# A change to a kernel

A Trainium2 kernel in raw Bass. Each change is traced through the code before it is run; then its result is given, and at the end why.

## The inputs

From the reference program:

~~~python
D_MODEL = 2048
BATCH = 1
SEQ = 256
DEPTH = 1
DEC_BATCH = 8
DEC_SEQ = 4
PAST_LEN = 256
PAGE_SIZE = 128
GDN_HEADS = 8
GDN_DK = 128
GDN_DV = 128
GDN_CONV = 4
GDN_CHUNK = 64
GDN_QK_W = GDN_HEADS * GDN_DK
GDN_V_W = GDN_HEADS * GDN_DV
DSA_HEADS = 8
DSA_KV_HEADS = 2
DSA_HEAD_DIM = 128
IDX_HEADS = 8
IDX_DIM = 64
IDX_SCALE = IDX_HEADS ** -0.5 * IDX_DIM ** -0.5
DSA_TOPK = 256
Q_BLOCK = 128
ROPE_THETA = 500000.0
ROPE_FRACTION = 4
D_FF = 5632
FFN_CONV = 3
NORM_EPS = 1e-6
kernel_name = "hybrid_gdn_dsa_convffn_decode_step"
~~~

The reference program's inputs, by name, type and shape:

~~~text
x_prompt: float32 [1, 256, 2048]
x_sample: float32 [8, 4, 2048]
c_prompt: float32 [1, 2048]
c_sample: float32 [8, 2048]
cache_k: float32 [1, 20, 128, 2, 128]
cache_v: float32 [1, 20, 128, 2, 128]
cache_idx_k: float32 [1, 20, 128, 64]
page_table: int32 [8, 2]
state_gdn: float32 [1, 8, 8, 128, 128]
state_gdn_conv: float32 [1, 8, 3, 3072]
state_ffn_conv: float32 [1, 8, 2, 11264]
w_ada: float32 [1, 2048, 12288]
b_ada: float32 [1, 12288]
g_norm1: float32 [1, 2048]
w_in: float32 [1, 2048, 10328]
w_gdn_conv: float32 [1, 4, 3072]
a_log: float32 [1, 8]
dt_bias: float32 [1, 8]
g_gdn_norm: float32 [1, 128]
w_gdn_out: float32 [1, 1024, 2048]
w_dsa_out: float32 [1, 1024, 2048]
w_o: float32 [1, 2048, 2048]
g_norm2: float32 [1, 2048]
w_up: float32 [1, 2048, 11264]
w_ffn_conv: float32 [1, 3, 11264]
b_ffn_conv: float32 [1, 11264]
w_down: float32 [1, 5632, 2048]
g_final: float32 [2048]
~~~

## The kernel

This version passes the check below. Parts that the changes do not touch are left out, as marked.

~~~python
from contextlib import ExitStack
import numpy as np
import concourse.bass as bass
from concourse import mybir
P = 128
D_MODEL, SEQ, DB, TS = 2048, 256, 8, 4
PAGE, PAST, NPOOL = 128, 256, 20
H, DK, CONV = 8, 128, 4
QH, KV, HD = 8, 2, 128
IH, ID = 8, 64
D_FF, FCONV = 5632, 3
ROPE_THETA, EPS = 500000.0, 1e-6
NS = DB * TS
N = SEQ + NS
NC = 1 + DB
NCP = NC + NC % 2
# ... lines 17 to 24 stand in the diff
NCH = FT // FC
HB = 4
LV = 7
# ... lines 28 to 42 left out
PHASES = [("ada1", 2 * KT // CT * (KT // KS)), ("small", KT // KS), ("dsa", DSA_T // CT * (KT // KS)), ("z", Z_T // CT * (KT // KS)),
# ... lines 44 to 46 left out
BASE = {}
_b = 0
for _n, _c in PHASES:
    BASE[_n] = _b
# ... lines 51 to 53 left out
N_DSA, N_Z, N_QKV, N_IN = 1, 1 + DSA_T // CT, (DSA_T + Z_T) // CT, 1 + (DSA_T + Z_T + QKV_T) // CT
D_ORDER = (6, 7, 4, 5, 0, 1, 2, 3)
TURNED = (0, 1, 2, 3, 5, 6, 7, 8)
LO_TILE = (12, 13, 14, 15, 10, 11, 8, 9)
# ... lines 58 to 66 stand in the diff
    return 4 * ADA_GROUP[j // 4] + j % 4
def in_slot(j):
    n, s = divmod(j, KT // KS)
    if N_DSA <= n < N_Z:
        return BASE["dsa"] + D_ORDER[n - N_DSA] * (KT // KS) + s
    if n == N_IN - 1:
# ... lines 73 to 91 stand in the diff
BASE["mix"] = BASE["ada2"]
BASE["go"] = BASE["mix"] + NFILL
assert BASE["go"] + 2 * (KT // CT) == BASE["wo"]
PST, NTAIL = 21, 5
NPAIR, QST = H // 2, 22
# ... lines 97 to 103 stand in the diff
        at += w[k]
# ... lines 105 to 108 left out
def quad_at(p):
    return divmod(QUAD_POS.index(p), QST) if p in QUAD_POS else None
# ... lines 111 to 117 stand in the diff
def go_slot(j):
    return BASE["out"] + 12 * (j // 2) + 8 + j % 2
# ... lines 120 to 127 left out
def ffn_slots():
    per, up_of = 4 * (KT // KS) + KT // CT, (0, KT // KS, 2 * (KT // KS) + KT // CT, 3 * (KT // KS) + KT // CT)
# ... lines 130 to 139 left out
def constants():
# ... lines 141 to 181 left out
    sel = np.zeros((P, H), f)
# ... lines 183 to 198 stand in the diff
    ALU, ACT, AX = mybir.AluOpType, mybir.ActivationFunctionType, mybir.AxisListType
    ds = bass.ds
    ctx = ExitStack()
    with ctx:
        base0 = ((nc.sbuf_base + 31) // 32) * 32
        class Place:
            def __init__(self, at):
                self.at = at
            def take(self, name, shape, dt=f32):
                size = 4 * int(np.prod(shape[1:]))
                t = nc.alloc_sbuf_tensor_at(name, shape, dt, offset=self.at)
                self.at += (size + 31) // 32 * 32
                return t
        fixed = Place(base0)
        consts_at = fixed.at
        consts = fixed.take("consts", [P, sum(CONST_SIZE.values())])
        cv, off = {}, 0
# ... lines 216 to 221 left out
        ident, ones = cv["ident"], cv["ones"]
        lev = cv["lev"].rearrange("p (l i) -> p l i", l=LV)
        lev_s = cv["lev_s"].rearrange("p (l i) -> p l i", l=2)
        maskb = cv["maskb"].rearrange("p (b i) -> p b i", b=DB)
        rope = cv["rope"].rearrange("p (m n) -> p m n", m=4)
        rotm = cv["rotm"].rearrange("p (m n) -> p m n", m=2)
        causal = cv["causal"].rearrange("p (c k) -> p c k", c=2)
# ... lines 229 to 239 stand in the diff
        raw_a = fixed.take("raw_a", [P, RAW_A, KS, CT * P])
        hi_a = fixed.take("hi_a", [P, RING_A, KS, CT * P], f32r)
        ring_at = fixed.at
# ... lines 243 to 247 left out
        rest_c = Place(fixed.at).take("rest_c", [P, RAW - RAW_I, KS, CT * P], f32r)
        raw_c = fixed.take("raw_c", [P, RAW - RAW_I, KS, CT * P])
# ... lines 250 to 261 stand in the diff
        dsa_at = pl.at
        do_r = Place(dsa_at).take("do_r", [P, DSA_T, N], f32r)
# ... lines 264 to 317 left out
        np_ = Place(rows_at)
        sq = np_.take("sq", [P, 2, N])
        ht_at = np_.at
        hs = Place(ht_at).take("hs", [P, KT, NS])
# ... lines 322 to 328 stand in the diff
        dec = Place(gp.at).take("dec", [P, 4, P])
# ... lines 330 to 379 left out
        mix = Place(qkv_at + 2 * H * N * 4).take("mix_hi", [P, KT, N], f32r)
# ... lines 381 to 395 left out
        bank = [ctx.enter_context(nc.psum_tensor(f"bank{i}", [P, 512], f32)) for i in range(8)]
        hs_p = bank[2][:, :].rearrange("p (k n) -> p k n", k=KT)
        def sem(name):
            return ctx.enter_context(nc.semaphore(name))
# ... lines 400 to 406 stand in the diff
        grp_free = [sem(f"grp_free{i}") for i in range(4)]
        c_in = sem("c_in")
        const_in, x_in, out_done = sem("const_in"), sem("x_in"), sem("out_done")
        x_back = [sem("x_back0"), sem("x_back1")]
        c_ready = sem("c_ready")
        sq_ready, sq_used, ssq_ready, rs_ready = sem("sq_ready"), sem("sq_used"), sem("ssq_ready"), sem("rs_ready")
        xr_ready, sq_sum = sem("xr_ready"), sem("sq_sum")
        x_in2 = sem("x_in2")
        h_t, h_hi_ready, h_lo_ready = sem("h_t"), sem("h_hi_ready"), sem("h_lo_ready")
        hs_t, hs_hi, hs_lo = sem("hs_t"), sem("hs_hi"), sem("hs_lo")
        conv_w, conv_y, conv_used, conv_z = sem("conv_w"), sem("conv_y"), sem("conv_used"), sem("conv_z")
# ... lines 418 to 427 left out
        ada_free, pd_done, mix_part, mix_cast = sem("ada_free"), sem("pd_done"), sem("mix_part"), sem("mix_cast")
# ... lines 429 to 451 left out
        def raw_at(name, j, i=0, per=0):
            s_ = BASE[name] + j
            first, _, size, before = next(t for t in stretches if t[0] <= s_ < t[1])
            return (s_ - first) % size, before[(s_ - first) % size] + (s_ - first) // size + i * (per // size)
        def wait_group(eng, name, g, i=0, per=0):
# ... lines 457 to 461 left out
            else:
                j, per_j = 4 * g + 3, 4 * per
# ... lines 464 to 477 stand in the diff
        def turned_tiles(m):
# ... lines 479 to 485 left out
        def _(sp):
            def load(r, use, slot):
# ... lines 488 to 496 stand in the diff
            def gather_ik(k):
                b, g, pid = page_of(k)
                u = ID * (b % 2)
                sp.dma_start(ik_c[u:u + ID, b // 2, PAGE * g:PAGE * (g + 1)],
                              A["cik"][ds(pid, 1), :, :].rearrange("s p n -> (s p) n")).then_inc(X["ikl"], 16)
            def gather_kv(k):
                b, g, pid = page_of(k)
                sp.dma_start(kt_c[:, b, :, PAGE * g:PAGE * (g + 1)],
                              A["ck"][ds(pid, 1), :, :].rearrange("s p (k n) -> (s p) k n", k=KV)).then_inc(X["kvl"], 16)
                sp.dma_start(v_c[:, b, g, :],
                              A["cv"][ds(pid, 1), :, :].rearrange("s p n -> (s p) n")).then_inc(X["kvl"], 16)
            for n, (first, end, size, before) in enumerate(stretches):
                if n == 0:
                    for j in range(BASE["in"]):
                        r, use = raw_at("ada1", j)
# ... lines 512 to 517 left out
                if n == 1:
                    for j in range(4 * N_IN):
                        r, use = raw_at("in", j)
                        load_one(r, use, in_slot(j))
                        if j == RAW_I - 1:
                            sp.dma_start(consts[:, CONST_1:], A["consts"][:, CONST_1:]).then_inc(const_in, 16)
                        if j == RAW_I:
                            sp.wait_ge(X["load"], 16)
# ... lines 526 to 528 left out
                        if 0 <= j - RAW_I - 8 < 16:
                            gather_kv(j - RAW_I - 8)
                    continue
# ... lines 532 to 543 stand in the diff
                loops = (end - first) // size
                with sp.Fori(0, loops) as i:
# ... lines 546 to 549 left out
            for j, at in enumerate(ffn_slots()):
                r, use = raw_at("ffn", j)
                load_one(r, use, at)
            for part, (k0, k1) in enumerate(((0, 5), (5, 10), (10, 14), (14, KT))):
                sp.wait_ge(y_ready, k1)
# ... lines 555 to 557 left out
            for m in range(2):
                sp.wait_ge(sout[m], 16 * H // 2)
        @block.gpsimd
        def _(pool):
            for r in range(RAW):
                pool.sem_inc(raw_free[r], 1)
            pool.sem_inc(ring_free, RING)
            pool.sem_inc(sq_used, 2)
            pool.sem_inc(h_lo_ready, HB)
            def lo(name, j, i=0, per=0):
# ... lines 568 to 585 stand in the diff
            run("ffn", 8, NSLOTS - BASE["ffn"] - 8, 8)
        @block.scalar
        def _(act):
# ... lines 589 to 592 left out
            act.dma_start(c_f[:, :, :].rearrange("p k n -> p (k n)"), A["c"]).then_inc(c_in, 16)
            act.dma_start(consts[:, 0:CONST_1], A["consts"][:, 0:CONST_1]).then_inc(const_in, 16)
            act.dma_start(vec[:, :], A["vec"]).then_inc(const_in, 16)
            act.dma_start(heads_v[:, :], A["heads_v"]).then_inc(const_in, 16)
            act.dma_start(ptab[:, :], A["ptab"]).then_inc(X["load"], 16)
            def hi(name, j, i=0, per=0):
# ... lines 599 to 610 stand in the diff
                act.wait_ge(sq_used, i * 2 + (n - 1) * KT + s_ + 1)
                A_(sq[:, s_, :], x[:, ds(i * 2 + s_, 1), :].rearrange("p k n -> p (k n)"),
                   ACT.Square).then_inc(sq_ready, 1)
            def rms(n):
# ... lines 615 to 617 left out
                A_(bank[7][:, 0:N], bank[7][:, 0:N], ACT.Exp, scale=-0.5).then_inc(rs_ready, 1)
            def square_quad(q):
                act.wait_ge(x_in if q < 2 else x_in2, 16)
                A_(sq1[:, 4 * q:4 * q + 4, :], x[:, 4 * q:4 * q + 4, :], ACT.Square).then_inc(sq_ready, 1)
# ... lines 622 to 629 left out
            def round_samples(b):
                act.wait_ge(hs_t, b + 1)
                A_(h_hi[:, 4 * b:4 * b + 4, SEQ:], hs[:, 4 * b:4 * b + 4, :], ACT.Copy).then_inc(hs_hi, 1)
            def tiles_round():
                for k in range(KT):
                    if k in (0, 4):
                        act.wait_ge(hs_t, 5 + k // 4)
                        ks = slice(0, 4) if k == 0 else slice(4, KT)
                        A_(h_hi[:, ks, SEQ:], hs_p[:, ks, :], ACT.Copy).then_inc(hs_hi, 1)
                    act.wait_ge(h_t, KT // CT + k + 1)
                    A_(h_hi[:, k, 0:SEQ], bank[4 + k % 3][:, 0:SEQ], ACT.Identity,
                       bias=ada[:, 3 * KT + k, 0:1]).then_inc(h_hi_ready, 1)
# ... lines 642 to 652 stand in the diff
                if PAIR_AT <= n:
                    round_pair(n - PAIR_AT)
# ... lines 655 to 659 left out
            round_samples(3)
# ... lines 661 to 668 stand in the diff
                act.wait_ge(Q["up"], 8 * s + 2 * hq + 2)
# ... lines 670 to 685 left out
            def raw_copy(n):
                m = TURNED.index(n)
                bs, _ = grp("in", 2, n)
# ... lines 689 to 694 left out
            def v_copy(n):
                bs, _ = grp("in", 2, n)
# ... lines 697 to 702 left out
            def z_tiles(n):
                bs, _ = grp("in", 2, n)
# ... lines 705 to 710 left out
            def conv_w3(n):
                bs, _ = grp("in", 2, n)
# ... lines 713 to 912 left out
            def gate_tiles(j):
                what, m, _ = D_GROUPS[D_LAST[j]]
# ... lines 915 to 922 left out
            for p in range(NPOS):
# ... lines 924 to 927 left out
                if quad_at(p - 1) and quad_at(p - 1)[1] == QST - 1:
                    s = quad_at(p - 1)[0]
                    act.wait_ge(Q["og"], s + 1)
                    A_(og[:, 4 * s:4 * s + 4, SEQ:], z[:, 4 * s:4 * s + 4, SEQ:], ACT.Copy).then_inc(Q["oh"], 1)
                if p == NPOS - NTAIL:
                    pair_norm(NPAIR - 1)
                    pair_store(NPAIR - 1)
# ... lines 935 to 942 stand in the diff
            act.wait_ge(G["pe"], g_pe(NPAIR - 1, "s2"))
# ... lines 944 to 946 left out
            act.dma_start(hcx[:, :, 0:HI_F], A["ffn_hist"].rearrange("p (t n) -> p t n", t=2 * FT)).then_inc(hist_in, 16)
            for m in range(KT // CT):
                bs, _ = grp("go", 4, m)
# ... lines 950 to 975 left out
            def taps(name, g, y, t, i=0, per=0):
                bs, _ = grp(name, 2, g)
# ... lines 978 to 1032 left out
        @block.vector
        def _(dve):
# ... lines 1035 to 1053 stand in the diff
                dve.drain()
                STT(amul[:, k:k + CT, :], ada[:, KT + k:KT + k + CT, :], 1.0, vec[:, V_G1 + k:V_G1 + k + CT].unsqueeze(2).to_broadcast([P, CT, NC]),
                    ALU.add, ALU.mult).then_inc(h_t, 1)
            def add_squares(q):
                t = 4 * q
                dve.wait_ge(sq_ready, q + 1)
                T_(sq1[:, t:t + 2, :], sq1[:, t:t + 2, :], sq1[:, t + 2:t + 4, :], ALU.add)
                dve.drain()
                T_(sq1[:, t, :], sq1[:, t, :], sq1[:, t + 1, :], ALU.add).then_inc(sq_sum, 1)
            def scale_x(q):
                xq = x[:, 4 * q:4 * q + 4, :]
                T_(xq, xq, bank[7][:, 0:N].unsqueeze(1).to_broadcast([P, 4, N]), ALU.mult).then_inc(xr_ready, 1)
            def lo_pair(m):
                k = 2 * m
                dve.wait_ge(h_hi_ready, k + 2)
                T_(h_lo[:, k:k + 2, 0:SEQ], hf[:, k % HB:k % HB + 2, :], h_hi[:, k:k + 2, 0:SEQ].bitcast(f32),
                   ALU.subtract).then_inc(h_lo_ready, 2)
# ... lines 1071 to 1078 left out
            def lo_samples(b):
# ... lines 1080 to 1108 stand in the diff
            lo_pair(KT // CT - 2)
            cond_bias(KT // CT - 1)
# ... lines 1111 to 1346 left out
            def conv_taps(n):
                bs, _ = grp("in", 2, n)
# ... lines 1349 to 1389 left out
            def last_tables():
                dve.wait_ge(G["ln"], 1)
# ... lines 1392 to 1397 stand in the diff
            T_(lhs8[:, :, :], sm_iw[:, SEQ:].unsqueeze(1).to_broadcast([IH, IH, NS]),
               sel[0:IH, :].unsqueeze(2).to_broadcast([IH, IH, NS]), ALU.mult)
# ... lines 1400 to 1464 left out
            for n in range(U_0, N_IN + 1):
# ... lines 1466 to 1474 left out
                if n == N_QKV - 1:
# ... lines 1476 to 1481 stand in the diff
                    out_part(u)
                if n == N_IN - 4:
                    sample_rows()
# ... lines 1485 to 1505 stand in the diff
            def gated_sparse(j):
                what, m, _ = D_GROUPS[D_LAST[j]]
# ... lines 1508 to 1533 left out
            def pair_dve(u, k):
# ... lines 1535 to 1572 left out
                if k == 17:
                    dve.wait_ge(G["pe"], g_pe(u, "s1"))
                    CP(st_p[:, :, :].rearrange("p h n -> p (h n)"), bank[3][:, 0:2 * P]).then_inc(G["s1c"], 1)
                    for hh in range(2):
                        CP(o_t[:, 2 * hh, :], bank[4][:, 2 * hh * P:(2 * hh + 1) * P])
                if k == 18:
# ... lines 1579 to 1583 left out
                    for hh in range(2):
# ... lines 1585 to 1590 stand in the diff
                        h = 2 * u + hh
# ... lines 1592 to 1601 left out
            def quad_dve(s, k):
# ... lines 1603 to 1648 left out
                if k == 21:
# ... lines 1650 to 1658 stand in the diff
                    pair_dve(*pair_at(p))
                if quad_at(p):
                    quad_dve(*quad_at(p))
                if quad_at(p - 1) and quad_at(p - 1)[1] == QST - 1:
                    s = quad_at(p - 1)[0]
                    dve.wait_ge(Q["oh"], s + 1)
                    T_(og[:, H + 4 * s:H + 4 * s + 4, SEQ:], z[:, 4 * s:4 * s + 4, SEQ:],
                       og[:, 4 * s:4 * s + 4, SEQ:].bitcast(f32), ALU.subtract).then_inc(Q["ol"], 1)
                if p == NPOS - NTAIL:
                    pair_scale(NPAIR - 1)
                if p == NPOS - NTAIL + 2:
# ... lines 1670 to 1677 stand in the diff
                        gated_sparse(j)
                    if j in TURN_AT:
# ... lines 1680 to 1686 left out
            for m in range(KT // CT):
                bs, _ = grp("go", 4, m)
# ... lines 1689 to 1774 left out
            for n, (first, count) in enumerate(SUPERS):
# ... lines 1776 to 1778 left out
                for m in range(KT // CT):
                    bs, _ = grp(f"dn{n}", 2, m)
# ... lines 1781 to 1784 left out
            dve.wait_ge(rs_ready, 3)
# ... lines 1786 to 1788 left out
        def _(pe):
            MM = nc.tensor.matmul
            row = lambda a: a.rearrange("p k n -> p (k n)")
            def tr(out, in_, n):
# ... lines 1793 to 1838 stand in the diff
                q, cnt = split_at(name, j, i, per)
                pe.wait_ge(hi_ready, cnt + 1)
                for k in range(KS):
                    if tiles is not None:
                        pe.wait_ge(h_lo_ready, tiles + k + 1)
                    for c in range(CT):
                        w_ = w_hi[q][:, k, c * P:(c + 1) * P]
                        MM(banks[c][:, 0:N], w_, hi_of(k), start=(first and k == 0), stop=False)
                        ins = MM(banks[c][:, 0:N], w_, lo_of(k), start=False, stop=False)
# ... lines 1848 to 1854 stand in the diff
                ins.then_inc(raw_free[r], 1)
            def group(name, sets, g, j0, nslots, hi_t, lo_t, i=0, per_g=0, per_j=0, norm=None, chunk=None, mixed=False, within=None):
                bs, cnt = grp(name, sets, g, i, per_g)
                banks = (bank[2 * bs], bank[2 * bs + 1])
                pe.wait_ge(grp_free[bs], cnt + 1)
# ... lines 1860 to 1871 left out
            def norm_part(n, s_):
                pe.wait_ge(sq_ready, 4 + (n - 1) * KT + s_ + 1)
                MM(bank[7][:, 0:N], ones, sq[:, s_ % 2, :], start=(s_ == 0), stop=(s_ == KT - 1)).then_inc(sq_used, 1)
# ... lines 1875 to 1877 left out
            def first_sum(q):
                pe.wait_ge(sq_sum, q + 1)
# ... lines 1880 to 1896 stand in the diff
                m = TURNED.index(n)
                tiles, kind = turned_tiles(m)
                pe.wait_ge(X["raw"], m + 1)
# ... lines 1900 to 2051 left out
            for n in range(N_IN):
                bs, cnt = grp("in", 2, n)
                banks = (bank[2 * bs], bank[2 * bs + 1])
                pe.wait_ge(grp_free[bs], cnt + 1)
                for s_ in range(KT // KS):
# ... lines 2057 to 2059 left out
                        pe.wait_ge(h_hi_ready, (s_ + 1) * KS)
# ... lines 2061 to 2067 stand in the diff
                         s_ == 0, s_ == KT // KS - 1)
                    between(n, s_)
            def quad_read(s, k):
                return {0: (Q["bt"], s + 1), 1: (Q["nv"], s + 1), 2: (Q["xs"], 2 * s + 1), 3: (Q["t"], 3 * s + 2), 4: (Q["xs"], 2 * s + 2),
# ... lines 2072 to 2078 stand in the diff
                for c in range(CT):
                    last = MM(bank[7][:, TURN_COL + c * TB * NCP:TURN_COL + (c + 1) * TB * NCP], cond_t[:, c * P:(c + 1) * P],
                              cv["folds"], start=True, stop=True)
                last.then_inc(cond_done, 1)
            dh, dl = (lambda k: do_r[:, k, :]), (lambda k: do_r[:, LO_TILE[k], :])
# ... lines 2084 to 2093 stand in the diff
                    if i == 0:
                        bs, cnt = grp("in", 2, N_IN - 1)
                        pe.wait_ge(grp_free[bs], cnt + 2)
                    elif s_ == 0:
                        before, m0, _ = D_GROUPS[n - 1]
# ... lines 2099 to 2112 left out
            def pair_pe(u, k):
                part = lambda t, ch: qkv[:, t + 2 * u + ch // 2, (ch % 2) * P:(ch % 2 + 1) * P]
                if k == 0:
# ... lines 2116 to 2118 left out
                    else:
                        bs, cnt = grp("in", 2, N_IN - 2)
# ... lines 2121 to 2249 left out
            for p in range(NPOS):
                if pair_at(p):
                    pair_pe(*pair_at(p))
                if quad_at(p):
                    if turned:
                        pe.wait_ge(ada_free, turned)
# ... lines 2256 to 2259 left out
                for j in GAPS[p]:
                    fill(j, done)
                    turned += j in TURN_AT
# ... lines 2263 to 2269 stand in the diff
            mh, ml = (lambda k: mix[:, k, :]), (lambda k: mix_lo[:, k, :])
# ... lines 2271 to 2313 left out
    I = {k: np.asarray(v) for k, v in inputs.items()}
# ... lines 2315 to 2337 left out
    stream = np.concatenate([parts[n] for n, _ in PHASES])
# ... lines 2339 to 2341 left out
    A = {
        "stream": stream,
        "x": feature_major(np.concatenate([I["x_prompt"][0], time_major(I["x_sample"])])).reshape(P, -1),
        "c": feature_major(np.concatenate([I["c_prompt"], I["c_sample"], np.zeros((NCP - NC, D_MODEL), np.float32)])).reshape(P, -1),
        "consts": np.concatenate([c[n].reshape(P, -1) for n in CONST_SIZE], 1),
        "vec": np.concatenate([columns(I["b_ada"][0]), columns(I["g_norm1"][0]), columns(I["g_norm2"][0]), columns(I["g_final"]),
# ... lines 2348 to 2393 left out
~~~

## The check

Each version is built for the chip and then run in the instruction-level simulator with its race detector on. The run must end, and the outputs must be finite and agree with the reference within bounds. A version can fail by a data race, a semaphore race, a deadlock, NaN or inf, wrong values, a read of memory that it has not written, or a refusal by the build. The simulator fills memory that was never written with NaN and refuses most reads of bytes that still belong to an earlier tile.

## Change 1, to the kernel above

~~~diff
--- before.py
+++ after.py
@@ -17,8 +17,8 @@
 KT = D_MODEL // P
 KS, CT = 4, 2
 SLOT = KS * CT * P
-RAW, RAW_I, RAW_M, RAW_A = 8, 6, 5, 4
-RING, RING_I, RING_A = 4, 3, 2
+RAW, RAW_I, RAW_M, RAW_A = 8, 6, 6, 4
+RING, RING_I, RING_M, RING_A = 4, 3, 2, 2
 QKV_T, Z_T, DSA_T = 3 * H, H, 16
 FT = D_FF // P
 FC = 4
@@ -58,9 +58,6 @@
 U_0 = 10
 UNITS = KV + QH
 ADA_GROUP = [n // 2 + (n % 2) * (KT // CT) for n in range(2 * KT // CT)]
-WHOLE = [4 * n + 1 for n in range(4, 16)]
-SPLIT_BEFORE = [j - sum(1 for w in WHOLE if w < j) for j in range(2 * KT // CT * (KT // KS) + 1)]
-NSPLIT = SPLIT_BEFORE[-1]
 SQUARE_AT, RMS_AT, XR_AT, PAIR_AT = 3, 7, 8, 9
 SAMPLE_AT = {9: 0, 10: 1, 13: 2}
 def ada_slot(j):
@@ -73,19 +70,16 @@
         return BASE["qkv"] - KT // KS + s
     return BASE["in"] + j + (KT // KS if n >= N_QKV else 0)
 NA, ND = 4 * KT // CT * (KT // KS), (KT // CT) * (2 * (KT // KS) + H // KS)
-FILL = "AADAADAADAADD" * (ND // 5)
+FILL = "DAADAADAADAAD" * (ND // 5)
 D_GROUPS = [g for m in range(KT // CT) for g in (("gd", m, KT // KS), ("ds", m, H // KS))] + [("gg", m, KT // KS) for m in range(KT // CT)]
 D_SLOTS = [(n, s) for n, (_, _, k) in enumerate(D_GROUPS) for s in range(k)]
 NFILL = NA + ND
 assert FILL.count("A") == NA and FILL.count("D") == ND == len(D_SLOTS)
 KIND = [(k, FILL[:j].count(k)) for j, k in enumerate(FILL)]
-ON_DVE = [k == "A" and i % 2 == 1 for k, i in KIND]
-LO_BEFORE = [sum(1 for e in ON_DVE[:j] if e == ON_DVE[j]) for j in range(NFILL)]
-NDVE = sum(ON_DVE)
-A_LAST = [j for j, (k, i) in enumerate(KIND) if k == "A" and i % 4 == 3]
 TB = 4
-TURN_AT = {a + 1: g // TB for g, a in enumerate(A_LAST) if g % TB == TB - 1}
-LOOK = 2
+D_AT = [j for j, (k, _) in enumerate(KIND) if k == "D"]
+A_LAST = [j for j, (k, i) in enumerate(KIND) if k == "A" and i % KT == KT - 1]
+TURN_AT = {a + 1: g for g, a in enumerate(A_LAST)}
 TURN_COL = 4 * P - CT * TB * NCP
 D_LAST = {j: D_SLOTS[i][0] for j, (k, i) in enumerate(KIND) if k == "D" and D_SLOTS[i][1] == D_GROUPS[D_SLOTS[i][0]][2] - 1}
 assert all(KIND[j][0] == "D" for j in TURN_AT)
@@ -97,7 +91,7 @@
 NPOS = NPAIR * PST + NTAIL
 QUAD_POS = [1 + i * (NPAIR * PST - 2) // (2 * QST) for i in range(2 * QST)]
 def fill_gaps():
-    w = {"A": 8 * CT * P, "D": 24 * N}
+    w = {"A": 4 * CT * P, "D": 24 * N}
     total, at, gaps = sum(w[k] for k in FILL), 0, [[] for _ in range(NPOS)]
     for j, k in enumerate(FILL):
         gaps[min(NPOS - 1, (2 * at + w[k]) * NPOS // (2 * total))].append(j)
@@ -111,7 +105,7 @@
 def mix_slot(j):
     kind, i = KIND[j]
     if kind == "A":
-        return BASE["ada2"] + i
+        return BASE["ada2"] + TB * (KT // KS) * (i // KT) + i % KT // KS
     n, s = D_SLOTS[i]
     what, m, _ = D_GROUPS[n]
     return BASE["out"] + 12 * m + {"gg": 0, "gd": 4, "ds": 10}[what] + s
@@ -183,16 +177,16 @@
     sel[:H] = np.eye(H)
     c["sel"] = sel
     c["tsel"] = (np.arange(P)[:, None] % NS == np.arange(NS)[None, :]).astype(f)
-    c["folds"] = np.zeros((P, TB, NCP), f)
+    c["folds"], c["fold1"] = np.zeros((P, TB, NCP), f), np.zeros((P, NCP), f)
     for g in range(TB):
-        c["folds"][32 * g:32 * g + 2 * NCP, g] = np.concatenate([np.eye(NCP)] * 2)
+        c["folds"][32 * g:32 * g + NCP, g] = c["fold1"][32 * g:32 * g + NCP] = np.eye(NCP)
     c["eps"] = np.full((P, 1), EPS, f)
     c["one"] = np.ones((P, 1), f)
     return c
-CONST_SIZE = {"ident": P, "ones": P, "folds": TB * NCP, "eps": 1, "one": 1, "neg": P, "lev": LV * P, "neg_s": P, "lev_s": 2 * P, "pnm": NS, "maskb": DB * NS,
+CONST_SIZE = {"ident": P, "ones": P, "folds": TB * NCP, "fold1": NCP, "eps": 1, "one": 1, "neg": P, "lev": LV * P, "neg_s": P, "lev_s": 2 * P, "pnm": NS, "maskb": DB * NS,
               "bcol": DB, "rope": 4 * N, "rotm": 2 * P, "causal": 2 * SEQ, "causal_s": L_S,
               "sel": H, "tsel": NS}
-CONST_1 = 2 * P + TB * NCP + 2
+CONST_1 = 2 * P + (TB + 1) * NCP + 2
 DEAD = ("rope", "rotm", "causal", "causal_s")
 def decoder_step(nc, A, O):
     f32, f32r, i32 = mybir.dt.float32, mybir.dt.float32r, mybir.dt.int32
@@ -229,11 +223,10 @@
         causal_s, sel, eps_c, one_c = cv["causal_s"], cv["sel"], cv["eps"], cv["one"]
         vec = fixed.take("vec", [P, V_ALL])
         ada = fixed.take("ada", [P, 6 * KT, NC])
-        cact = fixed.take("cact", [P, KT, 2, NCP], f32r)
+        c_f = fixed.take("c_f", [P, KT, NCP])
         ptab = fixed.take("ptab", [1, DB * (PAST // PAGE)], i32)
         heads_v = fixed.take("heads_v", [H, 2])
-        cond_t = Place(fixed.at).take("cond_t", [P, CT * P])
-        rsb = fixed.take("rsb", [P, N])
+        cond_t = fixed.take("cond_t", [P, CT * P])
         h_hi = fixed.take("h_hi", [P, KT, N], f32r)
         h_lo = fixed.take("h_lo", [P, KT, N], f32r)
         rest_a = Place(fixed.at).take("rest_a", [P, RAW_A, KS, CT * P], f32r)
@@ -250,12 +243,16 @@
         three = lambda a, b, c_: [t[:, k, :, :] for t in (a, b, c_) for k in range(t.shape[1])]
         raw, rest, w_hi = three(raw_a, raw_b, raw_c), three(rest_a, rest_b, rest_c), three(hi_a, hi_b, hi_c)
         rest_at = fixed.at
+        raw_m = raw[0:5] + [Place(ring_at).take("raw_m", [P, KS, CT * P])[:, :, :]]
+        rest_m = rest[0:5] + [Place(ring_at).take("rest_m", [P, KS, CT * P], f32r)[:, :, :]]
         pl = Place(rest_at)
         x = pl.take("x", [P, KT, N])
         pd = Place(rest_at).take("pd", [P, KT, N])
         qkv_at = pl.at
         og = Place(qkv_at).take("og", [P, 2 * H, N], f32r)
         sq1 = Place(qkv_at).take("sq1", [P, KT, N])
+        cond_u = Place(qkv_at + 4 * KT * N).take("cond_u", [P, CT * P])
+        cond_2 = (cond_t, cond_u)
         qkv = pl.take("qkv", [P, QKV_T, N])
         z_at = pl.at
         z = pl.take("z", [P, Z_T, N])
@@ -322,7 +319,6 @@
         np_.at += 4 * HB * N
         hf = np_.take("hf", [P, HB, SEQ])
         amul = np_.take("amul", [P, KT, NC])
-        c_f = np_.take("c_f", [P, KT, NCP])
         gp = Place(ring_at + 2 * 4 * KS * CT * P)
         bt = gp.take("bt", [P, 2, 4, P])
         tt = gp.take("tt", [P, 8, P])
@@ -400,7 +396,7 @@
         raw_in = [sem(f"raw_in{i}") for i in range(RAW)]
         raw_free = [sem(f"raw_free{i}") for i in range(RAW)]
         hi_ready = sem("hi_ready")
-        lo_ready, lo_dve = sem("lo_ready"), sem("lo_dve")
+        lo_ready = sem("lo_ready")
         ring_free = sem("ring_free")
         cond_cp = sem("cond_cp")
         cond_done = sem("cond_done")
@@ -464,14 +460,23 @@
             r, use = raw_at(name, j, i, per_j)
             eng.wait_ge(raw_free[r], use + 2)
         def split_at(name, j, i=0, per=0):
-            if name == "ada1":
-                return SPLIT_BEFORE[j] % RING, SPLIT_BEFORE[j]
+            if name == "in":
+                return j % RING_I, j
+            if name == "mix":
+                return (KIND[j][1] + 1) % RING_M, 4 * N_IN + KIND[j][1]
             s_ = BASE[name] + j
-            cnt = s_ - len(WHOLE) + i * per
-            if s_ < BASE["go"]:
-                return (s_ - BASE["in"]) % RING_I, cnt
-            return (s_ + RING - 1) % RING, cnt
-        assert BASE["in"] % RING == 0 and len(WHOLE) % RING == 0 and BASE["go"] % RING == 0 and (BASE["go"] - BASE["in"]) % RING_I == 2
+            return (s_ + RING - 1) % RING, s_ - BASE["in"] - NA + i * per
+        assert BASE["go"] % RING == 0 and 4 * N_IN % RING_I == 1 and ND % RING_M == 0
+        def freed(name, j):
+            if name == "in":
+                return 1 + RING - RING_I
+            if name == "mix":
+                return 1 + RING - RING_M if KIND[j][1] else RING - RING_M
+            return 3 if (name, j) == ("go", 1) else 1
+        def raw_of(name, r):
+            return raw_m[r] if name == "mix" else raw[r]
+        def rest_in(name, r):
+            return rest_m[r] if name == "mix" else rest[r]
         def wait_fill(eng, j):
             r, use = raw_at("mix", j)
             eng.wait_ge(raw_free[r], use + 2)
@@ -488,9 +493,12 @@
                 sp.wait_ge(raw_free[r], use + 1)
                 sp.dma_start(raw[r].rearrange("p k c -> p (k c)"),
                              A["stream"][ds(slot, 1), :, :].rearrange("s p n -> (s p) n")).then_inc(raw_in[r], 16)
-            def load_one(r, use, at):
+            def load_one(r, use, at, ring=raw):
                 sp.wait_ge(raw_free[r], use + 1)
-                sp.dma_start(raw[r].rearrange("p k c -> p (k c)"), A["stream"][at, :, :]).then_inc(raw_in[r], 16)
+                sp.dma_start(ring[r].rearrange("p k c -> p (k c)"), A["stream"][at, :, :]).then_inc(raw_in[r], 16)
+            def load_four(r, use, at, k):
+                sp.wait_ge(raw_free[r], use + 1)
+                sp.dma_start(raw_m[r], A["stream"][ds(at, TB, step=KT // KS), :, k * CT * P:(k + 1) * CT * P].rearrange("s p n -> p s n")).then_inc(raw_in[r], 16)
             def page_of(k):
                 b, g = divmod(k, PAST // PAGE)
                 return b, g, sp.value_load(ptab[0:1, k:k + 1], min_val=0, max_val=NPOOL - 1)
@@ -532,12 +540,17 @@
                 if n == 2:
                     for j in range(NFILL):
                         r, use = raw_at("mix", j)
-                        load_one(r, use, mix_slot(j))
+                        if j == 5:
+                            sp.wait_ge(ring_free, RING + 4 * N_IN - 1)
+                        if KIND[j][0] == "A":
+                            load_four(r, use, mix_slot(j), KIND[j][1] % KS)
+                        else:
+                            load_one(r, use, mix_slot(j), raw_m)
                     continue
                 if n == 3:
                     for j in range(BASE["ffn"] - BASE["go"]):
                         r, use = raw_at("go", j)
-                        if j == RAW_M:
+                        if j == 5:
                             sp.wait_ge(G["pe"], g_pe(NPAIR - 1, "s2"))
                         load_one(r, use, go_slot(j) if j < 2 * (KT // CT) else BASE["go"] + j)
                     continue
@@ -568,18 +581,15 @@
                 r, _ = raw_at(name, j, i, per)
                 q, cnt = split_at(name, j, i, per)
                 pool.wait_ge(hi_ready, cnt + 1)
-                nc.gpsimd.tensor_tensor(rest[r], raw[r], w_hi[q].bitcast(f32), ALU.subtract).then_inc(lo_ready, 1)
+                nc.gpsimd.tensor_tensor(rest_in(name, r), raw_of(name, r), w_hi[q].bitcast(f32), ALU.subtract).then_inc(lo_ready, 1)
             def run(name, first, count, per):
                 with pool.Fori(0, count // per) as i:
                     for j in range(per):
                         lo(name, first + j, i, per)
-            pool.wait_ge(c_ready, 1)
-            nc.gpsimd.tensor_tensor(cact[:, :, 1, :], c_f[:, :, :], cact[:, :, 0, :].bitcast(f32), ALU.subtract).then_inc(c_ready, 1)
             for j in range(4 * N_IN):
                 lo("in", j)
-            for j in range(NFILL):
-                if not ON_DVE[j]:
-                    lo("mix", j)
+            for j in D_AT:
+                lo("mix", j)
             run("go", 0, BASE["ffn"] - BASE["go"], 8)
             for j in range(8):
                 lo("ffn", j)
@@ -599,12 +609,13 @@
                 r, use = raw_at(name, j, i, per)
                 q, cnt = split_at(name, j, i, per)
                 act.wait_ge(raw_in[r], use * 16 + 16)
-                act.wait_ge(ring_free, cnt + (2 if name == "go" and j in (1, 2) else 1) + {"in": RING - RING_I, "mix": RING - RING_I}.get(name, 0))
-                A_(w_hi[q], raw[r], ACT.Copy).then_inc(hi_ready, 1)
+                act.wait_ge(ring_free, cnt + freed(name, j))
+                if (name, j) == ("go", 3):
+                    last = max(k for k in range(NFILL) if raw_at("mix", k)[0] == 5)
+                    act.wait_ge(raw_free[5], raw_at("mix", last)[1] + 2)
+                A_(w_hi[q], raw_of(name, r), ACT.Copy).then_inc(hi_ready, 1)
             act.wait_ge(c_in, 16)
-            A_(c_f[:, :, :], c_f[:, :, :], ACT.Silu)
-            act.drain()
-            A_(cact[:, :, 0, :], c_f[:, :, :], ACT.Copy).then_inc(c_ready, 1)
+            A_(c_f[:, :, :], c_f[:, :, :], ACT.Silu).then_inc(c_ready, 1)
             def squares_of(n, i, s_, tile_done=None, before=0):
                 if tile_done is not None:
                     act.wait_ge(tile_done, i * 2 + (before + s_ + 1))
@@ -642,11 +653,8 @@
             def early_ln():
                 A_(rsq_s[:, :], eps_c, ACT.Ln, bias=eps_c)
             for n in range(2 * KT // CT):
-                for s_ in range(4):
-                    if 4 * n + s_ not in WHOLE:
-                        hi("ada1", 4 * n + s_)
-                    if s_ == 1 and SQUARE_AT <= n < SQUARE_AT + 4:
-                        square_quad(n - SQUARE_AT)
+                if SQUARE_AT <= n < SQUARE_AT + 4:
+                    square_quad(n - SQUARE_AT)
                 if n == RMS_AT:
                     act.wait_ge(const_in, 48)
                     rms(0)
@@ -661,8 +669,8 @@
             def hi_in(j):
                 if j < 4 * N_IN:
                     hi("in", j)
-                elif j < 4 * N_IN + LOOK:
-                    hi("mix", j - 4 * N_IN)
+                elif j == 4 * N_IN:
+                    hi("mix", 0)
             def state_load(s, hq):
                 act.dma_start(st[:, hq % 2, :, :].rearrange("p b n -> p (b n)"), A["state"][4 * s + hq, :, :]).then_inc(sin[hq % 2], 16)
             def state_store(s, hq):
@@ -935,8 +943,8 @@
                 if p == NPOS - NTAIL + 2:
                     pair_round(NPAIR - 1)
                 for j in GAPS[p]:
-                    if j + LOOK < NFILL:
-                        hi("mix", j + LOOK)
+                    if KIND[j][0] == "D" and KIND[j][1] + 1 < ND:
+                        hi("mix", D_AT[KIND[j][1] + 1])
                     if j in D_LAST:
                         gate_tiles(j)
             LA = 4
@@ -1035,19 +1043,15 @@
             V = nc.vector
             T_, S_, STT, CP = V.tensor_tensor, V.tensor_scalar, V.scalar_tensor_tensor, V.tensor_copy
             row = lambda a: a.rearrange("p k n -> p (k n)")
-            def ada_rest(j):
-                r, _ = raw_at("ada1", j)
-                q, n = split_at("ada1", j)
-                dve.wait_ge(hi_ready, n + 1)
-                T_(rest[r], raw[r], w_hi[q].bitcast(f32), ALU.subtract).then_inc(lo_dve, 1)
             def cond_copy(n):
-                q = 32 * (n % 2)
                 wait_group(dve, "ada1", n)
-                CP(cond_t[q:q + 2 * NCP, :], bank[2 * (n % 2)][0:2 * NCP, 0:CT * P]).then_inc(cond_cp, 1)
+                if n >= 2:
+                    dve.wait_ge(cond_done, n - 1)
+                CP(cond_2[n % 2][:, :], bank[2 * (n % 2)][:, 0:CT * P]).then_inc(cond_cp, 1)
             def cond_bias(m):
                 k = CT * m
                 halves = lambda a: a[:, 0:2 * KT, :].rearrange("p (q k) n -> p q k n", q=2)[:, :, k:k + CT, :]
-                dve.wait_ge(cond_done, m + 1)
+                dve.wait_ge(cond_done, 2 * m + 2)
                 T_(halves(ada), bank[2 * (m % 2) + 1][:, 0:CT * 2 * NCP].rearrange("p (c q n) -> p q c n", c=CT, q=2)[:, :, :, 0:NC],
                    vec[:, V_BADA:V_BADA + 2 * KT].rearrange("p (q k) -> p q k", q=2)[:, :, k:k + CT].unsqueeze(3).to_broadcast([P, 2, CT, NC]),
                    ALU.add).then_inc(grp_free[m % 2], 1)
@@ -1080,29 +1084,27 @@
                 k = slice(4 * b, 4 * b + 4)
                 dve.wait_ge(hs_hi, b + 1)
                 T_(h_lo[:, k, SEQ:], hs[:, k, :], h_hi[:, k, SEQ:].bitcast(f32), ALU.subtract).then_inc(hs_lo, 1)
+            for n in range(2):
+                V.memset(bank[2 * n][:, 0:CT * P], 0.0)
+            dve.drain()
             dve.sem_inc(cond_cp, 2)
-            V.memset(cond_t[:, :], 0.0)
-            dve.drain()
             for n in range(2 * KT // CT):
-                for s_ in range(4):
-                    if 4 * n + s_ not in WHOLE:
-                        ada_rest(4 * n + s_)
-                    if s_ == 0 and n >= 3 and n % 2 == 1:
-                        if n == 3:
-                            dve.wait_ge(const_in, 48)
-                        cond_bias((n - 3) // 2)
-                    if s_ == 1 and n >= 1:
-                        cond_copy(n - 1)
-                    if s_ == 2 and n > PAIR_AT:
-                        lo_pair(n - PAIR_AT - 1)
-                    if s_ == 2 and n - 2 in SAMPLE_AT:
-                        lo_samples(SAMPLE_AT[n - 2])
-                    if s_ == 2 and SQUARE_AT <= n < SQUARE_AT + 4:
-                        add_squares(n - SQUARE_AT)
-                    if s_ == 3 and XR_AT <= n < XR_AT + 4:
-                        if n == XR_AT:
-                            dve.wait_ge(rs_ready, 1)
-                        scale_x(n - XR_AT)
+                if n >= 1:
+                    cond_copy(n - 1)
+                if n >= 3 and n % 2 == 1:
+                    if n == 3:
+                        dve.wait_ge(const_in, 48)
+                    cond_bias((n - 3) // 2)
+                if n > PAIR_AT:
+                    lo_pair(n - PAIR_AT - 1)
+                if n - 2 in SAMPLE_AT:
+                    lo_samples(SAMPLE_AT[n - 2])
+                if SQUARE_AT <= n < SQUARE_AT + 4:
+                    add_squares(n - SQUARE_AT)
+                if XR_AT <= n < XR_AT + 4:
+                    if n == XR_AT:
+                        dve.wait_ge(rs_ready, 1)
+                    scale_x(n - XR_AT)
                 if n in SAMPLE_AT:
                     samples(SAMPLE_AT[n])
             cond_copy(2 * KT // CT - 1)
@@ -1392,6 +1394,8 @@
                 T_(tb[:, T_D, :], ik_t[:, :], tb[:, T_B, :], ALU.mult)
                 S_(tb[:, T_C, :], tb[:, T_C, :], DK ** -0.5, None, ALU.mult)
                 dve.drain()
+            def mix_clear():
+                V.memset(bank[2][:, 0:CT * P], 0.0).then_inc(cond_cp, 1)
             dve.wait_ge(const_in, 64)
             cos_part(0)
             dve.sem_inc(small_done, 1)
@@ -1476,6 +1480,8 @@
                     history()
                 if N_QKV <= n - 1 < N_IN - 1:
                     conv_taps(n - 1)
+                if n - 1 == N_IN - 2:
+                    mix_clear()
                 if 0 <= u < KV:
                     mask_p(u)
                 if 0 <= u < UNITS:
@@ -1485,21 +1491,15 @@
                 if n == N_IN - 3:
                     first_tables()
             last_tables()
-            def rest_of(j):
-                r, _ = raw_at("mix", j)
-                q, n = split_at("mix", j)
-                dve.wait_ge(hi_ready, n + 1)
-                T_(rest[r], raw[r], w_hi[q].bitcast(f32), ALU.subtract).then_inc(lo_dve, 1)
             def mix_copy(g):
                 wait_fill(dve, A_LAST[g])
-                if g >= TB and g % TB == 0:
-                    dve.wait_ge(cond_done, KT // CT + g // TB)
-                q = 32 * (g % TB)
-                CP(cond_t[q:q + 2 * NCP, :], bank[2][0:2 * NCP, 0:CT * P]).then_inc(cond_cp, 1)
+                if g:
+                    dve.wait_ge(cond_done, 2 * KT // CT + g)
+                CP(cond_t[:, :], bank[2][:, 0:CT * P]).then_inc(cond_cp, 1)
             def mix_bias(g):
                 t = 2 * KT + CT * TB * g
                 qc = lambda a: a.rearrange("p (q c) n -> p q c n", c=CT)
-                dve.wait_ge(cond_done, KT // CT + g + 1)
+                dve.wait_ge(cond_done, 2 * KT // CT + g + 1)
                 T_(qc(ada[:, t:t + CT * TB, :]),
                    bank[7][:, TURN_COL:TURN_COL + CT * TB * NCP].rearrange("p (c q n) -> p q c n", c=CT, q=TB)[:, :, :, 0:NC],
                    qc(vec[:, V_BADA + t:V_BADA + t + CT * TB].unsqueeze(2).to_broadcast([P, CT * TB, NC])), ALU.add).then_inc(ada_free, 1)
@@ -1585,6 +1585,7 @@
                         S_(o_t[:, 2 * hh + 1, :], bank[5][:, (2 + hh) * P:(3 + hh) * P], t_p(T_E, u, 2 * hh + 1), None, ALU.mult)
                 if k == 20:
                     dve.wait_ge(G["pe"], g_pe(u, "s2"))
+                    dve.drain()
                     if u:
                         dve.wait_ge(G["spout"], 16 * u)
                     for hh in range(2):
@@ -1650,9 +1651,6 @@
                     dve.wait_ge(Q["pe"], q_pe(s, "ot"))
                     zs = z[:, 4 * s:4 * s + 4, SEQ:]
                     STT(zs, col(0).rearrange("p (h n) -> p h n", h=4), vec[:, V_GN:V_GN + 1], zs, ALU.mult, ALU.mult).then_inc(Q["og"], 1)
-            for j in range(LOOK):
-                if ON_DVE[j]:
-                    rest_of(j)
             dve.wait_ge(out_done, 16 * 5)
             for p in range(NPOS):
                 if pair_at(p):
@@ -1670,8 +1668,6 @@
                     pair_gate(NPAIR - 1)
                     pair_lo(NPAIR - 1)
                 for j in GAPS[p]:
-                    if j + LOOK < NFILL and ON_DVE[j + LOOK]:
-                        rest_of(j + LOOK)
                     if j in A_LAST:
                         mix_copy(A_LAST.index(j))
                     if j in D_LAST:
@@ -1793,46 +1789,32 @@
                 return nc.tensor.transpose(out, in_, ident[0:n, 0:n])
             def wait_rest(name, j, i, per):
                 _, cnt = split_at(name, j, i, per)
-                if name == "ada1":
-                    pe.wait_ge(lo_dve, cnt + 1)
-                elif name == "mix" and ON_DVE[j]:
-                    pe.wait_ge(lo_dve, NSPLIT + LO_BEFORE[j] + 1)
-                elif name == "mix":
-                    pe.wait_ge(lo_ready, BASE["mix"] - BASE["in"] + LO_BEFORE[j] + 1)
-                else:
-                    pe.wait_ge(lo_ready, cnt + (1 - NSPLIT - (0 if name == "in" else NDVE)))
-            def cond_slot(name, out, j, s_, i=0, per=0):
-                r, _ = raw_at(name, j, i, per)
-                q, n = split_at(name, j, i, per)
-                pe.wait_ge(hi_ready, n + 1)
-                for k in range(KS):
-                    MM(out[0:2 * NCP, 0:CT * P], cact[:, s_ * KS + k, :, :].rearrange("p m n -> p (m n)"), w_hi[q][:, k, :],
-                       start=(s_ == 0 and k == 0), stop=False)
-                wait_rest(name, j, i, per)
-                for k in range(KS):
-                    last = MM(out[0:NCP, 0:CT * P], cact[:, s_ * KS + k, 0, :], rest[r][:, k, :],
-                              start=False, stop=(s_ * KS + k == KT - 1))
-                    if k == 0:
-                        last.then_inc(ring_free, 1)
-                last.then_inc(raw_free[r], 1)
-            def whole_slot(n, s_):
+                pe.wait_ge(lo_ready, cnt + 1)
+            def cond(n, s_):
                 r, use = raw_at("ada1", 4 * n + s_)
+                if s_ == 0:
+                    pe.wait_ge(cond_cp, n + 1)
                 pe.wait_ge(raw_in[r], use * 16 + 16)
                 for k in range(KS):
-                    last = MM(bank[2 * (n % 2)][0:NCP, 0:CT * P], c_f[:, s_ * KS + k, :], raw[r][:, k, :],
-                              start=False, stop=(s_ * KS + k == KT - 1))
+                    last = MM(bank[2 * (n % 2)][32 * k:32 * k + NCP, 0:CT * P], c_f[:, s_ * KS + k, :], raw[r][:, k, :],
+                              start=(s_ == 0), stop=(s_ == KT // KS - 1))
                 last.then_inc(raw_free[r], 1)
-            def cond(n, s_):
-                if s_ == 0:
-                    pe.wait_ge(cond_cp, n + 1)
-                cond_slot("ada1", bank[2 * (n % 2)], 4 * n + s_, s_)
-            def turn(m):
+            def cond_four(j, g, k):
+                r, use = raw_at("mix", j)
+                if k == 0:
+                    pe.wait_ge(cond_cp, 2 * KT // CT + g + 3)
+                pe.wait_ge(raw_in[r], use * 16 + 16)
+                for q in range(TB):
+                    last = MM(bank[2][32 * q:32 * q + NCP, 0:CT * P], c_f[:, k, :], raw_m[r][:, q, :], start=(k == 0), stop=(k == KT - 1))
+                last.then_inc(raw_free[r], 1)
+            def turn(n):
+                m, q = divmod(n, 2)
                 bs, cnt = grp("ada1", 2, m)
-                pe.wait_ge(cond_cp, 2 * m + 4)
+                pe.wait_ge(cond_cp, n + 3)
                 pe.wait_ge(grp_free[bs], cnt + 1)
                 for c in range(CT):
-                    last = MM(bank[2 * bs + 1][:, c * 2 * NCP:(c + 1) * 2 * NCP], cond_t[0:32 + 2 * NCP, c * P:(c + 1) * P],
-                              cv["folds"][0:32 + 2 * NCP, 0:2 * NCP], start=True, stop=True)
+                    last = MM(bank[2 * bs + 1][:, (2 * c + q) * NCP:(2 * c + q + 1) * NCP], cond_2[n % 2][:, c * P:(c + 1) * P],
+                              cv["fold1"], start=True, stop=True)
                 last.then_inc(cond_done, 1)
             def slot(name, j, hi_of, lo_of, banks, first, last_, i=0, per=0, tiles=None):
                 r, _ = raw_at(name, j, i, per)
@@ -1848,7 +1830,7 @@
                 wait_rest(name, j, i, per)
                 for k in range(KS):
                     for c in range(CT):
-                        ins = MM(banks[c][:, 0:N], rest[r][:, k, c * P:(c + 1) * P], hi_of(k),
+                        ins = MM(banks[c][:, 0:N], rest_in(name, r)[:, k, c * P:(c + 1) * P], hi_of(k),
                                  start=False, stop=(last_ and k == KS - 1))
                         if k == 0 and c == 0:
                             ins.then_inc(ring_free, 1)
@@ -1880,17 +1862,14 @@
                 last = MM(bank[7][:, 0:N], ones, sq1[:, 4 * q, :], start=(q == 0), stop=(q == 3))
                 if q == 3:
                     last.then_inc(ssq_ready, 1)
-            pe.wait_ge(c_ready, 2)
+            pe.wait_ge(c_ready, 1)
             for n in range(2 * KT // CT):
                 for s_ in range(KT // KS):
-                    if 4 * n + s_ in WHOLE:
-                        whole_slot(n, s_)
-                    else:
-                        cond(n, s_)
-                    if s_ == 2 and n >= 2 and n % 2 == 0:
-                        if n == 2:
+                    cond(n, s_)
+                    if s_ == 0 and n >= 1:
+                        if n == 1:
                             pe.wait_ge(const_in, 48)
-                        turn(n // 2 - 1)
+                        turn(n - 1)
                     if s_ == 3 and SQUARE_AT <= n < SQUARE_AT + 4:
                         first_sum(n - SQUARE_AT)
             def rotate(n):
@@ -2061,7 +2040,7 @@
                     if (n, s_) == (0, 0):
                         pe.wait_ge(cond_cp, 2 * KT // CT + 1)
                     if (n, s_) == (0, 1):
-                        turn(KT // CT - 1)
+                        turn(2 * KT // CT - 1)
                     if (n, s_) == (1, 0):
                         pe.wait_ge(const_in, 64)
                     slot("in", 4 * n + s_, lambda k: h_hi[:, s_ * KS + k, :], lambda k: h_lo[:, s_ * KS + k, :], banks,
@@ -2072,7 +2051,7 @@
                         5: (Q["t"], 3 * s + 3), 9: (Q["ksc"], s + 1), 10: (Q["r"], s + 1), 11: (Q["us"], s + 1), 12: (Q["o"], s + 1),
                         21: (Q["og"], s + 1)}.get(k, (Q["up"], 8 * s + k - 12) if k > 12 else (Q["t"], 3 * s + 3))
             def fill_turn(g, done):
-                pe.wait_ge(cond_cp, 2 * KT // CT + TB * (g + 1) + 2)
+                pe.wait_ge(cond_cp, 2 * KT // CT + g + 4)
                 pe.wait_ge(*(quad_read(*done) if done else (G["ln"], 1)))
                 if g:
                     pe.wait_ge(ada_free, g)
@@ -2084,10 +2063,7 @@
             def fill(j, done):
                 kind, i = KIND[j]
                 if kind == "A":
-                    g, s_ = divmod(i, KT // KS)
-                    if s_ == 0:
-                        pe.wait_ge(cond_cp, 2 * KT // CT + g + 2)
-                    cond_slot("mix", bank[2], j, s_)
+                    cond_four(j, *divmod(i, KT))
                 else:
                     n, s_ = D_SLOTS[i]
                     what, m, size = D_GROUPS[n]
@@ -2263,7 +2239,7 @@
             pe.wait_ge(G["ol"], NPAIR)
             pe.wait_ge(Q["ol"], 2)
             pe.wait_ge(g_sig, 2 * KT // CT)
-            pe.wait_ge(ada_free, 2 * KT // CT * 2 // TB)
+            pe.wait_ge(ada_free, NA // KT)
             oh, ol = (lambda k: og[:, k, :]), (lambda k: og[:, H + k, :])
             for m in range(KT // CT):
                 group("go", 4, m, 2 * m, 2, oh, ol)
~~~

### Trace

1. Hunks in diff order.
   - Sizes: RAW_M 5→6, new RING_M=2. WHOLE, SPLIT_BEFORE, ON_DVE, LO_BEFORE and LOOK go. FILL is reordered. TURN_AT now holds one turn per 16 A loads. The A weight is halved.
   - `mix_slot`, `folds`, new `fold1`, CONST_1.
   - SBUF: `cact` and `rsb` go; `c_f` and `cond_t` become fixed; new `raw_m`, `rest_m`, `cond_u`.
   - Semaphores: `lo_dve` goes; `split_at`, `freed` and the raw/rest selectors are rewritten.
   - SP: `load_four`, and a `ring_free` wait at mix 5.
   - Pool: D slots only. ACT: no ada1 rounding, one D lookahead, and a wait at go 3.
   - DVE: bank 0/2 memsets, `cond_copy`, `cond_bias`, `mix_clear`, `mix_copy`, `mix_bias`, a drain at k=20.
   - PE: `cond`, `cond_four`, `turn`, `fill_turn`, final ada_free count.

2. Constants. NA=4·8·4=128 and ND=8·(8+2)=80. One FILL period has 5 D and 8 A; times 16 gives 80 and 128. A index 15 is position 11 of the second period, and the next entry is D, so the TURN_AT assertion holds. NCP=10 and N_IN=1+48/2=25, so 4·N_IN=100. Then 100%3=1, 80%2=0, and the new asserts hold. CONST_1 covers ident, ones, folds, fold1, eps and one, in dict order.

3. `cond`, PE. For n=0, s_=0, four fp32 matmuls write bank 0, partitions 0-9, 32-41, 64-73, 96-105, each `start=True`. Does one start clear another's bits? The Trainium skill's PSUM page gives the zero region as the bank times the quadrants written, so each k clears only its own quadrant. Slots s_=1..3 accumulate k mod 4 there. Fold1 sums the four quadrants. The other partitions are read by `CP(cond_2[n % 2][:, :], bank[...][:, 0:CT * P])`; `V.memset(bank[2 * n][:, 0:CT * P], 0.0)`, drained before `sem_inc(cond_cp, 2)`, wrote them. No NaN enters the fold.

4. Counts in ada1. `cond(n,0)` waits cond_cp n+1, which is 2 plus copies 0..n-2: the bank is free. `turn(n)` waits n+3, copy n included. `cond_copy(n)` waits cond_done n-1, which is turn n-2, the last reader of that half. `cond_bias(m)` waits 2m+2. n=15: turn 15 sits at in(0,1), waits 18, and the final `cond_copy(15)` brings 18. In group 0 waits 17, so bank 0 was copied by copy 14. Turns q=0 and q=1 write columns (2c+q)·10, matching `"p (c q n)"`. Is there a cycle? Turn n-1 follows cond(n,0), and copy n-1 needs only turn n-3. None.

5. DVE ordering with `ada_rest` removed. `lo_pair(m)` runs at n=10+m and needs `cond_bias(m)` at n=2m+3; at m=5 that is 13 against 15. Samples 2 at n=13 follows cond_bias(5), whose last write is `amul`. The old path's removed waits between them were foreign `hi_ready` waits, for slots ACT rounded without needing that bias, so the removed waits did not order it. The guard, if any, is in the left-out body of samples and is unchanged.

6. const_in 48. Could the SP's fourth increment meet it early? PE waits at n=1, and in slot 5 cannot load before most of ada1 is freed. ACT's wait at n=7 gates rs_ready, which DVE needs at n=8, which holds PE soon after. Closed.

7. Rounding ring. In j uses j%3 and waits j+2, exactly slot j-3 freed (4+j-2). Mix D0: q=1, previous user 97, need 102, waits 100+2. D1: q=0, user 99, need 104, waits 101+3. D2: q=1, need 105, waits 102+3. go 0: q=3, unused in the mix. go 1: q=0, user D79, need 184, waits 181+3. go 2: q=1, user D78, need 183, waits 182+1. go 3: q=2 is the memory in question next.

8. `raw_m` slot 5 at ring_at. gp starts 8192 bytes above ring_at, and the old mix kept raw 4 and w_hi[2] live beside gp. With two 4096-byte slots, w_hi[2] must precede raw_b, since raw_b's two slots first would push it into gp. So raw_m[5] should alias w_hi[2], and raw[4] lies above it. The allocation lines are left out. w_hi[2]'s last user is in 98; SP waits `RING + 4 * N_IN - 1`=103, exactly 98 released, and PE released it after Pool's remainder. At go 3 ACT waits raw_free[5] for the last mix use, j=203. raw[5] proper is loaded at go 5, after the s2 wait. Closed on those terms.

9. `load_four`. Load i reads slots ada2+16g+(i%16)//4 with step 4, four of them, column block i%4. Thus q is group 4g+q and k is tile i%16, which `cond_four` multiplies by `c_f[:, k, :]`. folds maps quadrant q to block q, and g reaches 7: eight turns, as `NA // KT` waits. i=127 reads offsets 115, 119, 123, 127, within 128.

10. Mix counts. After ada1 cond_cp is 18; `mix_clear` makes 19. cond_four g=0 waits 19; fill_turn 0 waits 20; cond_four g=1 waits 20; fill_turn 7 waits 27=19+8. mix_copy g, for g of 1 or more, waits cond_done 16+g, mix_bias 17+g. All incrementers of cond_cp are DVE, of cond_done PE.

11. `mix_clear` writes bank 2 after `conv_taps(23)`. Group 23 has set 1, banks 2 and 3; group 24 uses 0 and 1. PE is finished with bank 2 if conv_taps waited on group 23, and cond_four waits on the clear. Could ACT's conv_w3(23) still be reading bank 2? The ordering inside conv_taps is left out. The printed lines show conv semaphores between the two engines but not their counts. This stays open.

12. lo_ready. Pool gives in 100, then the D's in D_AT order; PE waits cnt+1, 101 for D0 and 181 for go 0. ACT rounds D i+1 while PE is at D i, needing D i-1 released. Six raw slots cover the distance of three. hi("mix",0) is D0. No cycle.

13. SBUF. cact 1280 B and rsb 1152 B leave; c_f 640 and cond_t 1024 come, with fold1 40. Fixed space shrinks. cond_u begins where sq1's 16·N·4 bytes end, inside qkv. Its last read is turn 15, before qkv groups land. Other aliases there, and any hidden use of rsb, are left out.

14. c_f: DMA, ACT waits c_in, Silu in place, `then_inc(c_ready, 1)`, PE waits 1. The operand is fp32 against fp32 raw, legal. The k=20 drain adds ordering before o_t is read, where rest_of's waits are gone.

15. Weighing. Every printed count closes exactly. The riskiest new access is the load into ring_at, closed by `sp.wait_ge(ring_free, RING + 4 * N_IN - 1)` and the raw_free[5] wait at go 3. Next is mix_clear against ACT's read of bank 2, possible but unshown; a data race would be the form of a failure. The forecast is a pass.

Verdict before the run: it passes the check (chance of passing: 77 in 100).

### Result

The version passed the check. It also gave the right result on a Trainium2 chip.

## Why change 1 passed

A near version failed with a data race:

~~~text
RaceCondition: Single-core race (core 0)
READ(o_t_137) without proper synchronization with prior op WRITE(o_t_137) which is DVE instruction #577, but this READ is only synchronized with DVE instructions through #576.
Prior Instruction I-6519 : DVE TensorScalarPtr out=[dt.float32@o_t_137_set+128:[[512, 128], [1, 128]]] in=[dt.float32@bank5_set+256:[[512, 128], [1, 128]], dt.float32@tb_154_set+44:[[144, 128], [1, 1]]] op0=AluOpType.mult reverse0=False op1=AluOpType.bypass reverse1=False apply_transpose=False is_tensor_scalar_addr=False is_scalar_tensor_tensor=False is_tensor_tensor_scan=False negate_second_output=False 
[cut]
~~~

From that version to this one:

~~~diff
--- before.py
+++ after.py
@@ -1586,4 +1586,5 @@
                 if k == 20:
                     dve.wait_ge(G["pe"], g_pe(u, "s2"))
+                    dve.drain()
                     if u:
                         dve.wait_ge(G["spout"], 16 * u)
~~~

The easiest place to break is the hand-over of `o_t` inside DVE. Between the printed `if k == 18:` and `if k == 20:`, with lines 1579 to 1583 left out, `S_(o_t[:, 2 * hh + 1, :], bank[5]...` writes it. The k == 20 block follows `dve.wait_ge(G["pe"], g_pe(u, "s2"))` and, likely, reads it in its left-out lines. That PE count does not cover these writes, as the near run shows: a READ of `o_t_137` is synchronised only through DVE #576, while the write is #577. The write's output offset 128 and bank5 offset 256 match hh = 0. The message does not print the reader.

The only differing line is `dve.drain()` after that wait. It completes the earlier DVE writes before the read. The rule comes from the message: program order on DVE alone does not order the read. The Trainium skill agrees that a same-engine read after a write is not safe by itself.

In the old kernel, `rest_of(j + LOOK)` ran in the gaps. It waited on `hi_ready` and incremented `lo_dve`. Through PE, `ring_free` and ACT this likely formed a chain back to DVE that covered the write. The change removes those calls, and the drain replaces the ordering they gave.

The trace in hindsight. The forecast was right. Step 14 decided it: it tied the k=20 drain to `o_t` and to the removed `rest_of` waits, though in one line, and step 15 ranked the load at `ring_at` as riskier. The recounts hold: 103 for mix 5, 102, 104 and 105 for D0 to D2, 184 and 183 for go 1 and go 2, and 19 to 27 for `cond_cp`.

Step 5 (body of `samples`), step 8 (place of `w_hi[2]`), step 11 (`conv_taps` and `conv_w3`) and step 13 (other aliases, `rsb`) rest on left-out lines. Step 5's claim that the old waits ordered nothing there is not proved. The pass settles for the simulator step 11's doubt over bank 2 and those aliases. The passing version shows no second fault.

To carry over. When a change removes DVE work that carried cross-engine waits, look for DVE values written before it and read after it, and check that a drain or a wait covering the last write remains. A wait on PE covers only the DVE writes that PE had waited for, itself or through another engine.
